# A change to a kernel

A Trainium2 kernel in raw Bass. Each change is traced through the code before it is run; then its result is given, and at the end why.

## The inputs

From the reference program:

~~~python
D_MODEL = 1024
BATCH = 1
SEQ = 512
DEPTH = 2
HEAD_DIM = 64
GM_GROUPS = 4
GM_CHUNK = 128
GM_WIDTH = GM_GROUPS * HEAD_DIM
DA_HEADS = 4
DA_QK_DIM = HEAD_DIM // 2
DA_V_DIM = HEAD_DIM
DA_QK_WIDTH = DA_HEADS * 2 * DA_QK_DIM
DA_WIDTH = DA_HEADS * DA_V_DIM
NSA_HEADS = 8
NSA_KV_GROUPS = 2
NSA_WIDTH = NSA_HEADS * HEAD_DIM
NSA_KV_WIDTH = NSA_KV_GROUPS * HEAD_DIM
CMP_LEN = 32
CMP_STRIDE = 16
CMP_HIDDEN = 256
SLC_LEN = 64
SLC_TOPK = 16
WIN = 512
FORCE_BONUS = 1000.0
Q_BLOCK = 128
SLC_Q_BLOCK = 64
D_FF = 2816
ROPE_THETA = 10000.0
EPS = 1e-6
N_MOD = 9
D_MIX = GM_WIDTH + DA_WIDTH + NSA_WIDTH
IN_WIDTHS = (GM_WIDTH, GM_WIDTH,
             DA_QK_WIDTH, DA_QK_WIDTH, DA_WIDTH,
             NSA_WIDTH, NSA_KV_WIDTH, NSA_KV_WIDTH, NSA_KV_WIDTH,
             NSA_KV_WIDTH, NSA_KV_WIDTH, NSA_KV_WIDTH, 3 * NSA_HEADS)
D_IN = 2 * GM_WIDTH + 2 * DA_QK_WIDTH + DA_WIDTH + NSA_WIDTH + 6 * NSA_KV_WIDTH + 3 * NSA_HEADS
DEPTH_2 = 1
D_MIX_2 = D_MODEL
def setup_inputs(seed=0):
    out = dict(first_inputs(seed))
    for name, value in second_inputs(seed + 1).items():
        if name != "x":
            out[name + "_2"] = value
    return out
def setup_inputs(seed=0):
    import zlib
    import numpy as np
    out = dict(_drawn_inputs(seed))
    spreads = {}
    factors = {'gm_ln_g': 5.217, 'da_lambda': 8.0, 'da_sub_g': 4.984, 'nsa_cmp_pe': 28.253}
    for name, (base, spread) in spreads.items():
        noise = np.random.default_rng([zlib.crc32(name.encode()), seed]).standard_normal(out[name].shape)
        drawn = base * np.exp(spread * noise) if base else spread * noise
        out[name] = __import__('jax').numpy.asarray(drawn.astype(out[name].dtype))
    for name, factor in factors.items():
        out[name] = (out[name] * factor).astype(out[name].dtype)
    return out
~~~

## The kernel

This version passes the check below. Parts that the changes do not touch are left out, as marked.

~~~python
import math
from contextlib import ExitStack
import numpy as np
import concourse.bass as bass
from concourse import mybir
F32 = mybir.dt.float32
U32 = mybir.dt.uint32
F32R = mybir.dt.float32r
BF16 = mybir.dt.bfloat16
ALU = mybir.AluOpType
ACT = mybir.ActivationFunctionType
X = mybir.AxisListType.X
P = 128
D = 1024
S = 512
L = 2
KD = D // P
TT = S // P
FF = 2816
KF = FF // P
HD = 64
# ... lines 22 to 27 left out
TOP = 16
PH = 8
NSEL = PH * TOP
C_IDENT, C_ONES, C_BLK, C_MASK, C_ROTD, C_ROTN = 0, 128, 256, 384, 512, 640
# ... lines 32 to 35 left out
P_BADA, P_NG, P_LNG, P_BS, P_SUBG, P_LAMV, P_PE, P_ALL = 0, 72, 96, 352, 608, 609, 737, 784
Q_CAW, Q_CAB, Q_NG, Q_NB, Q_PSC, Q_CCW, Q_L1G, Q_L1B, Q_FG, Q_ALL = 0, 62, 64, 66, 68, 70, 76, 84, 92, 112
GU, DQ, DK, NQ, KC, VC, KS, KW, NZ = 0, 2, 4, 6, 10, 12, 14, 15, 16
# ... lines 39 to 45 left out
    def add(self, ins):
        ins.then_inc(self.sem, 1)
        self.n += 1
# ... lines 49 to 58 left out
def semaphores(nc, ctx, names, stage):
    sems = {}
    for n in names.split():
        n, _, many = n.partition("*")
        own = [ctx.enter_context(nc.semaphore(f"{stage}_{n}{k}" if many else f"{stage}_{n}")) for k in range(int(many or 1))]
        sems[n] = own if many else own[0]
    return sems
def zero(sp, sems):
    for own in sems.values():
        for s in own if isinstance(own, list) else [own]:
            sp.sem_clear(s)
class Handover:
    def __init__(self):
        self.before, self.now = None, None
    def take(self, nc, stage, names):
        ctx = ExitStack()
        self.now = (ctx, semaphores(nc, ctx, names, stage))
        return self.now[1]
    def use(self, sems):
        self.now = (None, sems)
        return sems
# ... lines 80 to 85 left out
        self.before = self.now
def modulate(nc, T, link, n):
    c = slice(24 * n, 24 * n + 16)
    link(nc.vector.tensor_tensor(T.mod[:, c], T.raw[:, c], T.par[:, P_BADA + 24 * n:P_BADA + 24 * n + 16], ALU.add))
    link(nc.vector.scalar_tensor_tensor(T.gain[:, 8 * n:8 * n + 8], T.mod[:, 24 * n + 8:24 * n + 16], 1.0,
                                        T.par[:, P_NG + 8 * n:P_NG + 8 * n + 8], ALU.add, ALU.mult))
def modulate_gate(nc, T, link, n):
    c = slice(24 * n + 16, 24 * n + 24)
    link(nc.vector.tensor_tensor(T.mod[:, c], T.raw[:, c], T.par[:, P_BADA + 24 * n + 16:P_BADA + 24 * n + 24], ALU.add))
    if n != 1:
        link(nc.vector.tensor_scalar(T.mod[:, c], T.mod[:, c], 0.5, None, ALU.mult))
def mod_dot(nc, T, dve, M, row, prod, out, d):
    dve.wait_ge(M["m_dot"], d + 1)
    nc.vector.tensor_tensor_reduce(prod, row, T.crow[:, :], 1.0, 0.0, ALU.mult, ALU.add, out).then_inc(M["m_dot"], 1)
# ... lines 100 to 160 stand in the diff
                link.add(nc.vector.memset(T.eps[:, 0:1], EPS))
                link.add(nc.vector.memset(T.eps[:, 1:2], LN_EPS))
                link(nc.vector.memset(T.zero[:, :], 0.0))
                dve.wait_ge(M["lc_silu"], 1)
# ... lines 165 to 173 stand in the diff
                dve.wait_ge(M["lc_par"], 32)
                modulate(nc, T, link, 0)
        T.sems.leave()
S_SEMS = "w_in*2 w_hi w_lo w_mm "
Q_SEMS = "n_sq n_acc n_sum n_root n_rstd "
class Stream:
    def __init__(self, nc, T, M, first):
        self.nc, self.T, self.M, self.first = nc, T, M, first
    def ahead(self, sp=None, act=None, pool=None, pe=None):
        if sp is not None:
            for j in range(2):
                sp.sem_inc(self.M["w_in"][j], 32)
        if act is not None:
            act.sem_inc(self.M["w_hi"], 3)
        if pool is not None:
            pool.sem_inc(self.M["w_lo"], 5)
        if pe is not None:
            pe.sem_inc(self.M["w_mm"], 4)
    def load(self, sp, i, j):
        sp.wait_ge(self.M["w_lo"], i * 4 + j + 1)
        sp.dma_start(self.T.wraw[:, j % 2], self.T.d["wts"][self.first + i * 4 + j]).then_inc(self.M["w_in"][j % 2], 16)
    def landed(self, sp, n):
        sp.wait_ge(self.M["w_in"][n % 2], 16 * (n // 2) + 16)
    def round(self, act, i, j):
        act.wait_ge(self.M["w_in"][j % 2], i * 32 + 16 * (j // 2) + 16)
        act.wait_ge(self.M["w_mm"], i * 4 + j + 1)
        self.nc.scalar.activation(self.T.whi[:, j % 4], self.T.wraw[:, j % 2], ACT.Copy).then_inc(self.M["w_hi"], 1)
    def rest(self, pool, i, j):
        pool.wait_ge(self.M["w_hi"], i * 4 + j + 1)
        self.nc.gpsimd.tensor_tensor(self.T.wlo[:, j % 4], self.T.wraw[:, j % 2], self.T.whi[:, j % 4].bitcast(F32),
                                     ALU.subtract).then_inc(self.M["w_lo"], 1)
# ... lines 205 to 210 left out
    def slices(self, pe, i, j, out, xh, xl, k0, kt, first, last, x_split):
        pe.wait_ge(self.M["w_lo"], i * 4 + j + 3)
# ... lines 213 to 220 left out
    def pair(self, pe, out, xh, xl, x_split, n=0, done=0, order=range(KD)):
        pe.wait_ge(self.M["w_lo"], n + 4)
# ... lines 223 to 228 left out
def keep_busy(nc, T, pe, out, n, width=S):
    for _ in range(n):
        nc.tensor.matmul(out[:, 0:width], T.const[:, C_IDENT:C_IDENT + P], T.const[:, 0:width], start=True, stop=True,
                         skip_group_check=True)
class Sums:
    def __init__(self, nc, T, M, acc, sq, ps):
        self.nc, self.T, self.M, self.acc, self.sq, self.ps = nc, T, M, acc, sq, ps
    def square(self, act, o, done):
# ... lines 237 to 240 left out
        self.nc.scalar.activation(out, self.T.xT[:, o], ACT.Square).then_inc(self.M["n_sq"], 1)
    def add(self, pool, o):
        pool.wait_ge(self.M["n_sq"], o + 1)
        if o >= 2:
            pool.wait_ge(self.M["n_acc"], o - 1)
        self.nc.gpsimd.tensor_tensor(self.acc, self.acc, self.sq[:, o % 2], ALU.add).then_inc(self.M["n_acc"], 1)
    def total(self, pe):
# ... lines 248 to 250 left out
        pe.wait_ge(self.M["n_sq"], KD)
        self.nc.tensor.matmul(self.ps, ones, self.sq[:, (KD - 1) % 2], start=False, stop=True).then_inc(self.M["n_sum"], 1)
    def root(self, act):
        act.wait_ge(self.M["n_sum"], 1)
        self.nc.scalar.activation(self.T.rstd[:, :], self.ps, ACT.Sqrt, bias=self.T.eps[:, 0:1]).then_inc(self.M["n_root"], 1)
    def rstd(self, dve):
        dve.wait_ge(self.M["n_root"], 1)
        self.nc.vector.reciprocal(self.T.rstd[:, :], self.T.rstd[:, :]).then_inc(self.M["n_rstd"], 1)
N_SEMS = "n_u n_hi n_lo "
def norm_split(nc, T, M, u, hi, lo, gain, shift, act=None, dve=None):
# ... lines 261 to 284 left out
def ffn(nc, T, layer, which):
# ... lines 286 to 295 left out
    with ExitStack() as ctx:
        M = T.sems.use(T.ffn_last) if which else T.sems.take(nc, "ffn", FFN_SEMS)
# ... lines 298 to 307 left out
        c3.enter_context(nc.sbuf_tensor("f_hold" + str(which), [P, 2 * (KF - KL), S], F32R))
# ... lines 309 to 319 left out
        psN = ctx.enter_context(nc.psum_tensor("f_psN" + str(which), [P, S], F32))
# ... lines 321 to 360 left out
            def _(pool):
                W.ahead(pool=pool)
                with pool.Fori(0, KF // 2) as i:
                    W.rest(pool, i, 3)
                    for j in range(3):
                        W.rest(pool, i + 1, j)
                for o in range(KD):
                    for n in range(UP + 3 + 3 * o, UP + 6 + 3 * o):
                        W.rest(pool, n // 4, n % 4)
                    if 1 <= o < KD - 1:
                        Q.add(pool, o)
            @block.scalar
            def _(act):
                W.ahead(act=act)
                norm_split(*norm, act=act)
                def silu(i, g):
                    act.wait_ge(M["w_mm"], i * 4 + 2 * g + 5)
                    act.wait_ge(M["f_prod"], i * 2 + g + 1)
                    nc.scalar.activation(sg[:, g], ps[:, 2 * g], ACT.Silu).then_inc(M["f_silu"], 1)
                with act.Fori(0, KF // 2) as i:
                    W.round(act, i, 3)
                    silu(i, 0)
                    W.round(act, i + 1, 0)
                    W.round(act, i + 1, 1)
                    silu(i, 1)
                    W.round(act, i + 1, 2)
                if not which:
                    act.wait_ge(M["f_lam"], 1)
                    nc.scalar.activation(lt[:, 0:2], lt[:, 0:2], ACT.Exp).then_inc(M["f_exp"], 1)
                nc.scalar.activation(lt[:, 3:4], T.eps[:, 0:1], ACT.Sqrt).then_inc(M["f_pre"], 1)
                for o in range(KD):
                    for n in range(UP + 3 + 3 * o, UP + 6 + 3 * o):
                        W.round(act, n // 4, n % 4)
                    Q.square(act, o, M["f_res"])
                Q.root(act)
            @block.tensor
            def _(pe):
                W.ahead(pe=pe)
                keep_busy(nc, T, pe, ps[:, 3], 2)
                W.pair(pe, ps, hh, hl, M["n_lo"])
                for j in (2, 3):
                    W.times(pe, 0, j, ps[:, j], hh, hl)
                with pe.Fori(1, KF // 2) as i:
                    for j in range(4):
                        pe.wait_ge(M["f_prod"], i * 2 + j // 2 + 1)
                        W.times(pe, i, j, ps[:, j], hh, hl)
                for o in range(KD):
                    if o >= 2:
                        pe.wait_ge(M["f_res"], o - 1)
                    for c, (k0, kt) in enumerate(PIECES):
                        n = UP + 3 * o + c
                        hi = [ah[:, k] if k < KL else ahe[:, k - KL] for k in range(KF)]
                        lo = [al[:, k] if k < KL else ale[:, k - KL] for k in range(KF)]
                        W.slices(pe, n // 4, n % 4, psD[:, o % 2], hi, lo, k0, kt, c == 0, c == 2,
                                 M["f_act"] if o == 0 else None)
                Q.total(pe)
                keep_busy(nc, T, pe, psD[:, 0], 9, 256)
# ... lines 418 to 421 left out
                dve.sem_inc(M["m_dot"], 1)
# ... lines 423 to 488 left out
def proj_mix(nc, T, layer):
    with ExitStack() as ctx:
        M = T.sems.take(nc, "proj_mix", N_SEMS + S_SEMS + "n_h p_rope p_wt p_tmm p_tout z_act z_dve "
                                "r_w r_rot r_t1 r_rope r_ch r_var r_root r_tri r_vn r_gelu r_sq r_sg r_y r_sig "
                                "c_w1 c_pe c_zero c_mm1 c_silu c_mm2 c_k c_rot")
# ... lines 494 to 498 left out
        st = sb("r_st", [P, 3, 16])
# ... lines 500 to 526 left out
        with nc.Block() as block:
            @block.sync
            def _(sp):
                T.sems.zero_before(sp)
                W.ahead(sp=sp)
                sp.dma_start(wtok, T.d["wtok"][layer]).then_inc(M["p_wt"], 16)
                W.load(sp, 1, 0)
                sp.dma_start(T.rope[:, :], T.d["rope"]).then_inc(M["p_rope"], 16)
                for n in range(5, 10):
                    W.load(sp, n // 4, n % 4)
                sp.wait_ge(M["c_pe"], 16)
                sp.dma_start(wsT, T.d["ws"][layer]).then_inc(M["r_w"], 16)
                sp.dma_start(w2, T.d["w2"][layer]).then_inc(M["r_w"], 16)
                sp.dma_start(w2d, T.d["w2d"][layer]).then_inc(M["r_w"], 16)
                sp.wait_ge(M["p_tmm"], 2 * TT)
                sp.dma_start(w1a, T.d["w1"][layer, :, 0:24]).then_inc(M["c_w1"], 16)
                sp.dma_start(w1b, T.d["w1"][layer, :, 24:32]).then_inc(M["c_w1"], 16)
                for n in range(10, PROJ_T + 4):
                    W.load(sp, n // 4, n % 4)
                for n in (2, 3):
                    W.landed(sp, PROJ_T + n)
# ... lines 548 to 583 left out
            def _(act):
# ... lines 585 to 596 left out
                for s in range(ROPE0 + 1, PROJ_T + 1):
                    z = Z_ORDER[s - 1]
                    act.wait_ge(M["w_mm"], s + 4)
                    if z >= DQ:
                        scale = 32 ** -0.5 if DQ <= z < DK else 64 ** -0.5 if NQ <= z < NQ + 4 else 1.0
# ... lines 602 to 617 left out
            def _(pe):
# ... lines 619 to 635 left out
                def compress(kv):
                    pe.wait_ge(M["c_w1"], 32)
                    pe.wait_ge(M["c_pe"], 16)
                    for a in range(2):
                        for l in range(16):
                            n = 16 * kv + l
                            w = w1a[:, n] if n < 24 else w1b[:, n - 24]
                            mm = nc.tensor.matmul(hidden[:, kv, a], w[:, a * P:(a + 1) * P],
                                                  blk[:, kv, l].rearrange("p g c -> p (g c)"),
                                                  start=kv == 0 and a == 0 and l == 0, stop=kv == 1 and a == 1 and l == 15,
                                                  skip_group_check=True)
# ... lines 647 to 784 left out
def soft_attention(nc, T):
# ... lines 786 to 790 left out
    SLOTS = 4
# ... lines 792 to 797 left out
    with ExitStack() as ctx:
        M = T.sems.take(nc, "soft_attention", "a_s a_nm a_e a_pr a_ch a_t a_te a_pv a_o "
                                "a_cs a_cm a_ce a_cp a_ct a_cte a_gate b_sq b_sum b_mean b_root b_wide b_mm b_y")
# ... lines 801 to 810 left out
        sq = sb("a_sq", [P, 2, S])
        root = sb("a_root", [P, 16])
        rstd = sb("a_rstd", [P, 16])
        den = sb("a_den", [P, 16])
        inv = sb("a_inv", [P, 16])
        nlam = sb("a_nlam", [P, 8])
        wide = sb("a_wide", [P, 16, HD])
# ... lines 818 to 824 left out
        with nc.Block() as block:
            @block.sync
            def _(sp):
                T.sems.zero_before(sp)
            @block.tensor
            def _(pe):
# ... lines 831 to 859 left out
                def values(v):
# ... lines 861 to 864 left out
                    for k in range(i + 1):
                        for b in range(1 if da else 2):
                            for r in range(2):
                                c = TD + t * P + 64 * r if da else (TVS, TVW)[b] + 64 * r
                                prob = PT[:, v % 2, r, 0, k] if da else PT[:, v % 2, b, r, k]
                                mm = nc.tensor.matmul(psO[64 * r:64 * r + 64, i * P:(i + 1) * P],
# ... lines 871 to 873 left out
                                                      skip_group_check=True)
                    if not da and i == TT - 1:
                        pe.wait_ge(M["a_cte"], t + 1)
                        mm = nc.tensor.matmul(psO[:, :], T.vcmp[:, :], ctp[:, :], start=False, stop=True,
                                              skip_group_check=True)
# ... lines 879 to 933 left out
            def _(act):
                def exps(g):
# ... lines 936 to 939 left out
                    for h in range(2):
# ... lines 941 to 943 left out
                        nc.scalar.activation(pb[:, g % SLOTS, h, 0:n], psS[:, g % 2, h, 0:n], ACT.Exp,
                                             bias=nm[:, g % SLOTS, h:h + 1], scale=1.0,
# ... lines 946 to 974 left out
            def _(dve):
# ... lines 976 to 989 left out
                def weigh(g):
# ... lines 991 to 994 left out
                    if da:
                        first = 8 * t + 2 * i + s
# ... lines 997 to 1075 left out
def out_proj(nc, T, at):
    with ExitStack() as ctx:
        M = T.sems.take(nc, "out_proj", S_SEMS + Q_SEMS + "x_hi x_lo o_res o_pre")
# ... lines 1079 to 1081 left out
        sq = ctx.enter_context(nc.sbuf_tensor("o_sq", [P, 2, S], F32))
        pre = ctx.enter_context(nc.sbuf_tensor("o_pre", [P, 16], F32))
        W = Stream(nc, T, M, at)
        ps = ctx.enter_context(nc.psum_tensor("o_ps", [P, 4, S], F32))
        psN = ctx.enter_context(nc.psum_tensor("o_psN", [P, S], F32))
# ... lines 1087 to 1089 left out
            def _(sp):
                T.sems.zero_before(sp)
                W.ahead(sp=sp)
                for n in range(4, OUT_T + 4):
                    W.load(sp, n // 4, n % 4)
                for n in (2, 3):
                    W.landed(sp, OUT_T + n)
            @block.scalar
            def _(act):
                W.ahead(act=act)
                for k in range(KD):
                    nc.scalar.activation(yh[:, k], T.y[:, k], ACT.Copy).then_inc(M["x_hi"], 1)
                W.round(act, 0, 3)
                nc.scalar.activation(pre[:, 0:1], T.eps[:, 0:1], ACT.Sqrt).then_inc(M["o_pre"], 1)
                for o in range(KD):
                    n = o + 4
                    if n < OUT_T + 3:
                        W.round(act, n // 4, n % 4)
                    Q.square(act, o, M["o_res"])
                Q.root(act)
            @block.gpsimd
            def _(pool):
                W.ahead(pool=pool)
                W.rest(pool, 0, 3)
                for o in range(KD):
                    n = o + 4
                    if n < OUT_T + 3:
                        W.rest(pool, n // 4, n % 4)
                    if 1 <= o < KD - 1:
                        Q.add(pool, o)
            @block.tensor
            def _(pe):
                W.ahead(pe=pe)
                keep_busy(nc, T, pe, ps[:, 3], 1)
                W.pair(pe, ps, yh, yl, M["x_lo"])
                for n in range(2, OUT_T):
                    if n >= 4:
                        pe.wait_ge(M["o_res"], n - 3)
                    W.times(pe, n // 4, n % 4, ps[:, n % 4], yh, yl)
                Q.total(pe)
                keep_busy(nc, T, pe, ps[:, 0], 4)
            @block.vector
            def _(dve):
                split(nc, M, T.y, yh, yl, dve)
                for o in range(KD):
                    dve.wait_ge(M["w_mm"], o + 5)
                    xt = T.xT[:, o]
                    nc.vector.scalar_tensor_tensor(xt, ps[:, o % 4], T.mod[:, o + 40:o + 41], xt, ALU.mult,
                                                   ALU.add).then_inc(M["o_res"], 1)
                Q.rstd(dve)
# ... lines 1140 to 1143 left out
def second_mix(nc, T):
# ... lines 1145 to 1151 left out
    scale = HD ** -0.5
# ... lines 1153 to 1162 left out
    with ExitStack() as ctx:
        M = T.sems.take(nc, "second_mix", S_SEMS + "x_f x_hi x_lo p_wt v_tmm z_act z_dve "
                                "v_w v_pad v_diag v_ch v_conv v_dmm v_dc v_win v_pool v_mu v_cen v_sq v_var v_root v_rcp "
                                "v_nrm v_sc v_y k_c k_s k_sig k_scan k_w k_t k_te k_pv k_o "
                                "o_res n_acc l_mu l_cen l_sq l_sum l_root l_r")
# ... lines 1168 to 1177 left out
        take = sb("k_take", [P, 2, sum(widths)])
# ... lines 1179 to 1186 left out
        first = sb("v_first", [P, 2, 16])
# ... lines 1188 to 1211 left out
        with nc.Block() as block:
            @block.sync
            def _(sp):
                T.sems.zero_before(sp)
                W.ahead(sp=sp)
                sp.dma_start(pw[:, :, :], T.d["pw"]).then_inc(M["v_w"], 16)
                for n in range(4, 8):
                    W.load(sp, n // 4, n % 4)
                sp.dma_start(wt[:, :, :], T.d["wtok2"]).then_inc(M["p_wt"], 16)
                for n in range(8, MIX_T + 4):
                    W.load(sp, n // 4, n % 4)
                for n in (2, 3):
                    W.landed(sp, MIX_T + n)
# ... lines 1225 to 1335 left out
            def _(act):
# ... lines 1337 to 1345 left out
                def odds(un):
# ... lines 1347 to 1350 left out
                    for out, sign in ((stay, -scale), (take, scale)):
                        nc.scalar.activation(out[:, hd % 2, cols], psS[:, un % 2, 0:widths[i]], ACT.Sigmoid,
                                             scale=sign).then_inc(M["k_sig"], 1)
# ... lines 1354 to 1373 left out
                for s in range(2, NZ2 + 1):
# ... lines 1375 to 1396 left out
                    if s in (13, 14):
                        a = s - 13
                        act.wait_ge(M["v_dmm"], a + 3)
                        nc.scalar.activation(y[:, 2 + a], psD[:, :], ACT.Copy,
                                             scale=q1[:, Q_PSC + a:Q_PSC + a + 1]).then_inc(M["v_dc"], 1)
# ... lines 1402 to 1418 left out
                for a in range(2):
                    act.wait_ge(M["v_nrm"], a + 1)
                    nc.scalar.activation(h[:, a], h[:, a], ACT.Silu, scale=q1[:, Q_NG + a:Q_NG + a + 1],
                                         bias=q1[:, Q_NB + a:Q_NB + a + 1]).then_inc(M["v_y"], 1)
# ... lines 1423 to 1438 left out
                def add(out, src, a, by):
                    nc.gpsimd.tensor_tensor(out[:, a, PADP:], src[:, a, PADP:], src[:, a, PADP - by:PADP + S - by],
                                            ALU.add).then_inc(M["v_win"], 1)
# ... lines 1442 to 1468 left out
            def _(dve):
# ... lines 1470 to 1502 left out
                for s in range(3, NZ2 + 1):
# ... lines 1504 to 1539 left out
                    if s == 11:
# ... lines 1541 to 1543 left out
                        for n, rows, a in parts:
                            inv = T.const[rows, C_INVC + 16 * a:C_INVC + 16 * a + 16]
# ... lines 1546 to 1550 left out
                        for n, rows, a in parts:
                            nc.vector.tensor_tensor(pooled[rows, a, 0:16], first[rows, a], pin[rows, a, PADP:PADP + 16],
                                                    ALU.subtract).then_inc(M["v_pool"], 1)
# ... lines 1554 to 1567 left out
                    if s == 15:
                        dve.wait_ge(M["v_mu"], 1)
                        for a in range(2):
                            nc.vector.tensor_tensor(h[:, a], h[:, a], psD[:, :], ALU.subtract).then_inc(M["v_cen"], 1)
# ... lines 1572 to 1574 left out
                nc.vector.reciprocal(T.rstd[:, :], T.rstd[:, :]).then_inc(M["v_rcp"], 1)
                out(1)
                dve.wait_ge(M["v_rcp"], 1)
                for a in range(2):
                    nc.vector.tensor_tensor(h[:, a], h[:, a], T.rstd[:, :], ALU.mult).then_inc(M["v_nrm"], 1)
# ... lines 1580 to 1587 left out
                for k in range(KD):
                    nc.vector.tensor_tensor(T.xT[:, k], T.xT[:, k], psD[:, :], ALU.subtract).then_inc(M["l_cen"], 1)
                dve.wait_ge(M["l_root"], 1)
                nc.vector.reciprocal(T.rstd[:, :], T.rstd[:, :]).then_inc(M["l_r"], 1)
        T.sems.leave()
def choose(nc, T, B, link, dve, M, n):
# ... lines 1594 to 1603 left out
    nc.vector.tensor_scalar(B["dif"], B["best"], B["best"][:, 0:1], None, ALU.subtract).then_inc(M["h_dif"], 1)
# ... lines 1605 to 1608 left out
    iota = T.const[:, C_IOTA:C_IOTA + TOP].unsqueeze(1).to_broadcast(full)
    for m in range(2):
        link.add(nc.vector.tensor_tensor(eq[:, m], B["partf"][:, m].unsqueeze(2).to_broadcast(full), iota,
                                         ALU.is_equal))
    link.wait()
    for m in range(2):
        link.add(nc.vector.tensor_tensor(eq[:, m], eq[:, m], B["ti"][:, m].unsqueeze(1).to_broadcast(full),
# ... lines 1616 to 1621 left out
    dve.wait_ge(M["h_exp"], n + 1)
    link(nc.vector.tensor_reduce(B["sum"], B["dif"], X, ALU.add))
    link(nc.vector.reciprocal(B["sum"], B["sum"]))
    link(nc.vector.tensor_scalar(T.gates[:, n], B["dif"], B["sum"], None, ALU.mult))
    dve.sem_inc(M["h_pick"], 1)
SLOTS_OWN = 4
def peer(nc, T):
    NQ2 = 2 * PH
    GROUPS = TT * PH
    FIRST, PAIR, FOUR = 24, 2, 4
    LOW, TOPS, SPARE, OWN = 5, 4, 2, SLOTS_OWN
# ... lines 1633 to 1645 stand in the diff
        dot, wgt, diag, aid = T.dot, T.wgt, T.diag, T.aid
        rest, st, mv = T.rest, T.st, T.mv
        tmp = q
        lnp = keys[:, :, :].rearrange("p n k -> p (n k)").rearrange("p (a d) -> p a d", a=2)
        r = q[:, :, :].rearrange("p n t -> p (n t)")
        spare = T.xT[:, :, :].rearrange("p (s k) t -> p s (k t)", k=4)
        early = [T.own[:, i] for i in range(OWN)] + [spare[:, i] for i in range(SPARE)]
        late = [T.low[:, i] for i in range(LOW)] + [T.top[:, i] for i in range(TOPS)] + early
        slots = late
        slot_of = [LOW + TOPS + j % EARLY if j < FIRST else (j - FIRST) % len(late) for j in range(TOTAL)]
# ... lines 1656 to 1661 left out
        psF = ctx.enter_context(nc.psum_tensor("g_psF", [P, 2, 2, S], F32))
        psQ = ctx.enter_context(nc.psum_tensor("e_psQ", [P, 2, S], F32))
        psS = ctx.enter_context(nc.psum_tensor("e_psS", [P, 2, S], F32))
        psX = psF[:, 1]
        ident = T.const[:, C_IDENT:C_IDENT + P]
        def landed(eng, j):
            eng.wait_ge(M["g_uv"][slot_of[j]], 16 * turn_of[j] + 16)
        with nc.Block() as block:
            @block.sync
            def _(sp):
                T.sems.zero_before(sp)
                W.ahead(sp=sp)
                for n in range(4, NQ2):
                    W.load(sp, n // 4, n % 4)
                    if n == 5:
# ... lines 1677 to 1686 stand in the diff
                def gather(j):
                    pool.wait_ge(M["h_pick"], j // TOP + 1)
                    if earlier[j] is not None:
                        pool.wait_ge(M["g_mm"], earlier[j] + 1)
                    elif j < FIRST:
                        if slot_of[j] >= LOW + TOPS + OWN:
                            pool.wait_ge(M["e_x"], 2 * TT)
                            pool.wait_ge(M["x_lo"], KD)
                    else:
                        pool.wait_ge(M["w_mm"], NQ2 + 4)
                    nc.gpsimd.indirect_dma_start(
                        slots[slot_of[j]], None, T.d["uv"],
                        bass.IndirectOffsetOnAxis(ap=T.idx[:, j // TOP, j % TOP:j % TOP + 1], axis=0)
                    ).then_inc(M["g_uv"][slot_of[j]], 16)
                for n in (3, 4, 5, 6, 7):
                    W.rest(pool, n // 4, n % 4)
                for j in range(EARLY):
                    gather(j)
                for n in range(SLOT0, NQ2):
                    if n + 3 < NQ2:
                        W.rest(pool, (n + 3) // 4, (n + 3) % 4)
                    if n > SLOT0:
                        for j in range(EARLY + PAIR * (n - SLOT0 - 1), min(EARLY + PAIR * (n - SLOT0), FIRST)):
                            gather(j)
                for j in range(FIRST, TOTAL):
                    gather(j)
            @block.tensor
            def _(pe):
# ... lines 1715 to 1726 left out
                def turn(n):
                    t, half = divmod(n, 2)
                    pe.wait_ge(M["x_n"], 4 * half + 4)
                    if n >= 2:
                        pe.wait_ge(M["e_xo"], n - 1)
                    for k in range(4):
                        mm = nc.tensor.transpose(psX[:, half, k * P:(k + 1) * P],
                                                 T.xT[:, 4 * half + k, t * P:(t + 1) * P], ident)
# ... lines 1735 to 1738 left out
                def own_row(t):
                    if t >= 2:
                        pe.wait_ge(M["g_cp"], t - 1)
                    pe.wait_ge(M["e_xo"], 2 * TT)
                    for c in range(2):
                        nc.tensor.matmul(psF[:, t % 2, c], aid[:, :], xtok[:, t, c * S:(c + 1) * S], start=True,
                                         stop=False, skip_group_check=True)
                def experts(s):
                    j0, size = sets[s]
                    for k in range(size):
                        j = j0 + k
                        t = j // (PH * TOP)
                        if j % (PH * TOP) == 0:
                            own_row(t)
                        landed(pe, j)
                        pe.wait_ge(M["g_diag"], j + 1)
                        for c in range(2):
# ... lines 1756 to 1761 stand in the diff
                W.pair(pe, psQ, xh, xl, M["x_lo"])
                pe.wait_ge(M["g_al"], 1)
                turn(0)
                turn(1)
                scores(0)
                scores(1)
                for n in range(2, NQ2 + 1):
                    if n < NQ2:
# ... lines 1770 to 1777 left out
                for s in range(NQ2 - SLOT0, len(sets)):
                    experts(s)
            @block.scalar
            def _(act):
                W.ahead(act=act)
                def query(n):
# ... lines 1784 to 1786 left out
                    nc.scalar.activation(q[:, n % 2], psQ[:, n % 2], ACT.Copy).then_inc(M["e_q"], 1)
                def keep(n):
                    act.wait_ge(M["e_top"], n + 1)
                    nc.scalar.activation(scores_kept[:, n], psS[:, n % 2, 2 * P:4 * P], ACT.Copy).then_inc(M["e_sv"], 1)
                def turned(n):
                    t, half = divmod(n, 2)
                    act.wait_ge(M["e_x"], n + 1)
                    nc.scalar.activation(xtok[:, t, half * S:(half + 1) * S], psX[:, half], ACT.Copy).then_inc(M["e_xo"], 1)
                def exponents(n):
                    act.wait_ge(M["h_dif"], n + 1)
                    nc.scalar.activation(B["dif"], B["dif"], ACT.Exp).then_inc(M["h_exp"], 1)
                def weights(s):
                    j0, size = sets[s]
                    act.wait_ge(M["g_dot"], j0 + size)
                    nc.scalar.activation(dot[:, s % 4, 0:size], dot[:, s % 4, 0:size],
                                         ACT.Gelu_apprx_tanh).then_inc(M["g_gelu"], 1)
                    act.wait_ge(M["g_w"], s + 1)
                    if s >= 4:
                        act.wait_ge(M["g_mm"], sum(sets[s - 4]))
                    for k in range(size):
                        nc.scalar.activation(diag[:, s % 4, k], ident, ACT.Copy,
                                             scale=wgt[:, s % 4, k:k + 1]).then_inc(M["g_diag"], 1)
                for k in range(KD):
                    act.wait_ge(M["x_t"], k + 1)
                    nc.scalar.activation(T.xT[:, k], tmp[:, k % 2], ACT.Identity,
                                         scale=T.q1[:, Q_L1G + k:Q_L1G + k + 1],
                                         bias=T.q1[:, Q_L1B + k:Q_L1B + k + 1]).then_inc(M["x_n"], 1)
                    act.wait_ge(M["x_n"], k + 1)
                    nc.scalar.activation(xh[:, k], T.xT[:, k], ACT.Copy).then_inc(M["x_hi"], 1)
# ... lines 1816 to 1837 left out
                        exponents(CHOSEN[n])
                for n in range(FIRST // TOP, GROUPS):
                    if n + 2 < GROUPS:
                        exponents(n + 2)
                    for i, s in enumerate(fours(n)):
                        weights(s)
                        if i == 1 and n % PH == 0 and n >= PH:
                            act.wait_ge(M["g_st"], n // PH)
# ... lines 1846 to 1851 stand in the diff
                def best(n, ts, sc):
                    at = [t * NQ2 + n for t in ts]
                    for i, m in enumerate(at):
                        link.add(nc.vector.max(T.topv[:, m, 0:8], sc[i]))
                    link.wait()
                    for i, m in enumerate(at):
                        link.add(nc.vector.match_replace(rest[:, i], T.topv[:, m, 0:8], sc[i], -3e38))
                    for i, m in enumerate(at):
# ... lines 1860 to 1876 left out
                def dots(s):
                    j0, size = sets[s]
                    if j0 == 0:
                        dve.wait_ge(M["e_xo"], 2 * TT)
                    for k in range(size):
                        j = j0 + k
                        u = slots[slot_of[j]][:, 0:D]
                        landed(dve, j)
                        nc.vector.tensor_tensor_reduce(u, u, xtok[:, j // (PH * TOP)], 1.0, 0.0, ALU.mult, ALU.add,
                                                       dot[:, s % 4, k:k + 1]).then_inc(M["g_dot"], 1)
                def gated(s):
                    j0, size = sets[s]
                    dve.wait_ge(M["g_gelu"], s + 1)
                    if s >= 4:
                        dve.wait_ge(M["g_diag"], sum(sets[s - 4]))
                    nc.vector.tensor_tensor(wgt[:, s % 4, 0:size], dot[:, s % 4, 0:size],
                                            T.gates[:, j0 // TOP, j0 % TOP:j0 % TOP + size], ALU.mult).then_inc(M["g_w"], 1)
                def final(t):
                    dve.wait_ge(M["g_mm"], PH * TOP * (t + 1))
                    if t == 0:
                        dve.wait_ge(M["g_ln"], 16)
                    else:
                        dve.wait_ge(M["g_out"], 16 * t)
                    for c in range(2):
                        link.add(nc.vector.bn_stats(st[:, c], psF[:, t % 2, c]))
                    link.wait()
                    nc.vector.bn_aggr(mv[:, 0:2], st[:, :, :]).then_inc(M["g_st"], 1)
                    dve.wait_ge(M["g_rt"], t + 1)
                    link(nc.vector.reciprocal(mv[:, 3:4], mv[:, 2:3]))
                    for c in range(2):
                        nc.vector.tensor_scalar(r[:, c * S:(c + 1) * S], psF[:, t % 2, c], mv[:, 0:1], mv[:, 3:4],
                                                ALU.subtract, ALU.mult).then_inc(M["g_ch"], 1)
                    dve.wait_ge(M["g_ch"], 2 * t + 2)
# ... lines 1910 to 1915 stand in the diff
                            dve.wait_ge(M["x_n"], k - 1)
                        nc.vector.tensor_tensor(tmp[:, k % 2], T.xT[:, k], T.rstd[:, :], ALU.mult).then_inc(M["x_t"], 1)
                    if k:
                        dve.wait_ge(M["x_hi"], k)
                        nc.vector.tensor_tensor(xl[:, k - 1], T.xT[:, k - 1], xh[:, k - 1].bitcast(F32),
                                                ALU.subtract).then_inc(M["x_lo"], 1)
                nc.vector.tensor_scalar(aid[:, :], ident, ALPHA, None, ALU.mult).then_inc(M["g_al"], 1)
                fresh(0)
# ... lines 1924 to 1932 left out
                for n in range(FIRST // TOP, GROUPS):
                    if n + 2 < GROUPS:
                        choose(nc, T, B, link, dve, M, n + 2)
                    for i, s in enumerate(fours(n)):
                        dots(s)
                        u = 2 * (n - FIRST // TOP) + i
                        if i < 2 and u < 2 * NQ2:
                            kept(u)
# ... lines 1941 to 1947 stand in the diff
    T = Tensors()
    T.d = d
    T.sems = Handover()
    with ExitStack() as ctx:
        sb = lambda n, s: ctx.enter_context(nc.sbuf_tensor(n, s, F32))
        T.const = sb("const", [P, C_ALL])
        T.xT = sb("xT", [P, KD, S])
        T.q1 = sb("q1", [P, Q_ALL])
        T.eps = sb("eps", [P, 16])
        T.zero = sb("zero", [P, P])
        with ExitStack() as cw:
            T.wraw = cw.enter_context(nc.sbuf_tensor("wraw", [P, 2, D], F32))
            T.whi = cw.enter_context(nc.sbuf_tensor("whi", [P, 4, D], F32R))
            T.wlo = cw.enter_context(nc.sbuf_tensor("wlo", [P, 4, D], F32R))
            T.rstd = cw.enter_context(nc.sbuf_tensor("rstd", [P, S], F32))
            first_block(nc, T)
            second_mix(nc, T)
            with ExitStack() as c2:
                s2 = lambda n, s, t=F32: c2.enter_context(nc.sbuf_tensor(n, s, t))
                T.xtok = s2("xtok", [P, TT, D])
                T.kept = s2("e_kept", [P, 2 * PH, 2 * P])
                T.own = s2("g_own", [P, SLOTS_OWN, 2 * D])
# ... lines 1970 to 1972 left out
                T.topv = s2("topv", [P, 2 * TT * PH, TOP])
                T.topi = s2("topi", [P, 2 * TT * PH, TOP], U32)
                T.idx = s2("idx", [P, TT * PH, TOP], U32)
# ... lines 1976 to 1995 left out
        T.low = sb("g_low", [P, 5, 2 * D])
        sb("g_hold", [P, S + TT * D + 4096 + SLOTS_OWN * 2 * D + 2048 + 2048 + 1024 + 3072 + 256 + 128 + small])
        T.top = sb("g_top", [P, 4, 2 * D])
        peer(nc, T)
def first_block(nc, T):
    with ExitStack() as c1:
        s1 = lambda n, s: c1.enter_context(nc.sbuf_tensor(n, s, F32))
        T.crow = s1("crow", [P, D])
        T.par = s1("par", [P, P_ALL])
        T.mod = s1("mod", [P, 80])
        T.gain = s1("gain", [P, 32])
        T.raw = s1("raw", [P, 112])
        T.lam = s1("lam", [P, 16])
        T.ffn_last = semaphores(nc, c1, FFN_SEMS, "ffn_last")
        first_modulation(nc, T)
        with nc.Block() as block:
            @block.sync
            def _(sp):
                T.sems.zero_before(sp)
        T.sems.use(T.ffn_last)
        T.sems.leave()
# ... lines 2017 to 2031 left out
def constants():
# ... lines 2033 to 2041 left out
    for at, cos, sin, half in ((C_ROTD, C_COSD, C_SIND, 16), (C_ROTN, C_COSN, C_SINN, 32)):
        inv = np.float32(10000.0) ** (-np.arange(half, dtype=np.float32) / np.float32(half))
# ... lines 2044 to 2073 left out
def layouts(i):
# ... lines 2075 to 2080 left out
    par = np.zeros((L, P, P_ALL), np.float32)
    for l in range(L):
# ... lines 2083 to 2087 left out
        par[l, :, P_SUBG] = np.tile(i["da_sub_g"][l], 2)
# ... lines 2089 to 2114 left out
                stream.append(tiles(i["w_in"][l], zc)[list(Z_ORDER)])
# ... lines 2116 to 2153 left out
~~~

## The check

Each version is built for the chip and then run in the instruction-level simulator with its race detector on. The run must end, and the outputs must be finite and agree with the reference within bounds. A version can fail by a data race, a semaphore race, a deadlock, NaN or inf, wrong values, a read of memory that it has not written, or a refusal by the build. The simulator fills memory that was never written with NaN and refuses most reads of bytes that still belong to an earlier tile. The race detector takes semaphore waits and drains, with what follows from them, as order. Queue order serves between TensorE's matmuls and transposes, except in the row-tile case below; on another engine it does not order a compute instruction's write after an earlier compute instruction's read, whatever the distance. It also counts as data races, when nothing orders them, two engines on one PSUM bank and 32-partition quadrant, reads included; two matmuls from different row tiles of one tiling mode into one bank and quadrant; and two Pool instructions in which different Q7 cores both read or both write the same 16 partitions, the cores being counted from each operand's start partition. A wait on an engine's compute instruction covers its earlier compute instructions. Most reads of SBUF or PSUM bytes last written under another tensor's name are refused, padding included.

## Change 1, to the kernel above

~~~diff
--- before.py
+++ after.py
@@ -100,61 +100,74 @@
 def first_modulation(nc, T):
     ROWS = 8
     with ExitStack() as ctx:
-        M = T.sems.take(nc, "first", "lc_c lc_silu lc_const lc_x lc_par m_row*8 m_dot m_ch n_sq n_sum n_root n_rstd "
-                                "w_in*2 w_hi w_lo")
+        M = T.sems.take(nc, "first", "lc_c lc_silu lc_const lc_x*2 lc_par m_row*8 m_dot m_ch m_pre n_sq n_sum n_root n_rstd n_wide n_copy "
+                                "w_in*4 w_hi w_lo")
         wrow = ctx.enter_context(nc.sbuf_tensor("m0_wrow", [P, ROWS, 2, D], F32))
         prod = ctx.enter_context(nc.sbuf_tensor("m0_prod", [P, D], F32))
         sq = ctx.enter_context(nc.sbuf_tensor("m0_sq", [P, 2, S], F32))
+        wide = ctx.enter_context(nc.sbuf_tensor("m0_wide", [P, TT, P], F32))
+        third = ctx.enter_context(nc.sbuf_tensor("m0_third", [P, D], F32))
+        pre = ctx.enter_context(nc.sbuf_tensor("m0_pre", [P, 16], F32))
         psN = ctx.enter_context(nc.psum_tensor("m0_psN", [P, S], F32))
+        psB = ctx.enter_context(nc.psum_tensor("m0_psB", [P, S], F32))
+        raws = [T.wraw[:, 0], T.wraw[:, 1], third[:, :]]
+        root, inv = T.eps[:, 4:8], T.eps[:, 8:12]
         with nc.Block() as block:
             @block.sync
             def _(sp):
                 sp.dma_start(T.crow[:, :], T.d["c"]).then_inc(M["lc_c"], 16)
                 for j in range(ROWS):
-                    if j == 2:
-                        sp.dma_start(T.xT[:, :, :], T.d["xT"]).then_inc(M["lc_x"], 16)
+                    if j == 3:
+                        sp.dma_start(T.const[:, :], T.d["const"]).then_inc(M["lc_const"], 16)
                     if j == 4:
-                        sp.dma_start(T.const[:, :], T.d["const"]).then_inc(M["lc_const"], 16)
-                    if j == 6:
-                        for n in range(2):
-                            sp.dma_start(T.wraw[:, n], T.d["wts"][n]).then_inc(M["w_in"][n], 16)
-                        sp.dma_start(T.par[:, :], T.d["par"][0]).then_inc(M["lc_par"], 16)
+                        for n in range(3):
+                            sp.dma_start(raws[n], T.d["wts"][n]).then_inc(M["w_in"][n], 16)
+                    if j == 5:
+                        for a in range(2):
+                            sp.dma_start(T.xT[:, 4 * a:4 * a + 4], T.d["xT"][:, 4 * a:4 * a + 4]).then_inc(M["lc_x"][a], 16)
                     sp.dma_start(wrow[:, j], T.d["ada"][0, j]).then_inc(M["m_row"][j], 16)
+                sp.dma_start(T.par[:, :], T.d["par"][0]).then_inc(M["lc_par"], 16)
                 sp.dma_start(T.q1[:, :], T.d["q1"]).then_inc(M["lc_par"], 16)
-                for n in (2, 3):
-                    sp.wait_ge(M["w_lo"], n - 1)
-                    sp.dma_start(T.wraw[:, n % 2], T.d["wts"][n]).then_inc(M["w_in"][n % 2], 16)
-                sp.wait_ge(M["w_in"][1], 32)
+                sp.wait_ge(M["w_lo"], 2)
+                sp.dma_start(T.wraw[:, 1], T.d["wts"][3]).then_inc(M["w_in"][3], 16)
+                sp.wait_ge(M["w_in"][3], 16)
             @block.scalar
             def _(act):
                 act.wait_ge(M["lc_c"], 16)
                 nc.scalar.activation(T.crow[:, :], T.crow[:, :], ACT.Silu).then_inc(M["lc_silu"], 1)
-                act.wait_ge(M["lc_x"], 16)
+                for n in range(3):
+                    act.wait_ge(M["w_in"][n], 16)
+                    nc.scalar.activation(T.whi[:, n], raws[n], ACT.Copy).then_inc(M["w_hi"], 1)
+                act.wait_ge(M["m_ch"], 3)
+                nc.scalar.activation(pre[:, 0:1], T.eps[:, 0:1], ACT.Sqrt).then_inc(M["m_pre"], 1)
                 for k in range(KD):
+                    act.wait_ge(M["lc_x"][k // 4], 16)
                     if k >= 2:
                         act.wait_ge(M["n_sum"], k - 1)
                     nc.scalar.activation(sq[:, k % 2], T.xT[:, k], ACT.Square).then_inc(M["n_sq"], 1)
                 act.wait_ge(M["n_sum"], KD)
-                act.wait_ge(M["m_ch"], 3)
-                nc.scalar.activation(T.rstd[:, :], psN[:, :], ACT.Sqrt, bias=T.eps[:, 0:1]).then_inc(M["n_root"], 1)
-                for n in range(3):
-                    act.wait_ge(M["w_in"][n % 2], 16 * (n // 2) + 16)
-                    nc.scalar.activation(T.whi[:, n], T.wraw[:, n % 2], ACT.Copy).then_inc(M["w_hi"], 1)
-            @block.gpsimd
-            def _(pool):
-                for n in range(3):
-                    pool.wait_ge(M["w_hi"], n + 1)
-                    nc.gpsimd.tensor_tensor(T.wlo[:, n], T.wraw[:, n % 2], T.whi[:, n].bitcast(F32),
-                                            ALU.subtract).then_inc(M["w_lo"], 1)
+                nc.scalar.activation(root, psN[:, 0:TT], ACT.Sqrt, bias=T.eps[:, 0:1]).then_inc(M["n_root"], 1)
+                act.wait_ge(M["n_wide"], 1)
+                nc.scalar.activation(T.rstd[:, :], psN[:, :], ACT.Copy).then_inc(M["n_copy"], 1)
             @block.tensor
             def _(pe):
                 pe.wait_ge(M["lc_const"], 16)
+                keep_busy(nc, T, pe, psB, 12)
                 for k in range(KD):
                     pe.wait_ge(M["n_sq"], k + 1)
-                    nc.tensor.matmul(psN[:, :], T.const[:, C_ONES:C_ONES + P], sq[:, k % 2], start=k == 0,
-                                     stop=k == KD - 1).then_inc(M["n_sum"], 1)
+                    for t in range(TT):
+                        mm = nc.tensor.matmul(psN[:, t:t + 1], sq[:, k % 2, t * P:(t + 1) * P],
+                                              T.const[:, C_ONES:C_ONES + 1], start=k == 0 and t == 0,
+                                              stop=k == KD - 1 and t == TT - 1, skip_group_check=True)
+                    mm.then_inc(M["n_sum"], 1)
+                    keep_busy(nc, T, pe, psB, 1, P)
+                pe.wait_ge(M["n_rstd"], 2)
+                for t in range(TT):
+                    mm = nc.tensor.matmul(psN[:, t * P:(t + 1) * P], wide[:, t], T.const[:, C_IDENT:C_IDENT + P],
+                                          start=True, stop=True, skip_group_check=True)
+                mm.then_inc(M["n_wide"], 1)
                 pe.wait_ge(M["m_dot"], 2 * ROWS)
-                keep_busy(nc, T, pe, psN, 2)
+                keep_busy(nc, T, pe, psB, 3)
             @block.vector
             def _(dve):
                 link = Chain(dve, M["m_ch"])
@@ -165,9 +178,16 @@
                 dve.sem_inc(M["m_dot"], 1)
                 for d in range(2 * ROWS):
                     j = d // 2
-                    if d == 2 * ROWS - 2:
+                    if d == 8:
+                        for n in range(3):
+                            dve.wait_ge(M["w_hi"], n + 1)
+                            nc.vector.tensor_tensor(T.wlo[:, n], raws[n], T.whi[:, n].bitcast(F32),
+                                                    ALU.subtract).then_inc(M["w_lo"], 1)
+                    if d == 12:
                         dve.wait_ge(M["n_root"], 1)
-                        nc.vector.reciprocal(T.rstd[:, :], T.rstd[:, :]).then_inc(M["n_rstd"], 1)
+                        nc.vector.reciprocal(inv, root).then_inc(M["n_rstd"], 1)
+                        dve.wait_ge(M["n_rstd"], 1)
+                        nc.vector.tensor_copy(wide[:, :, :], inv.unsqueeze(2).to_broadcast([P, TT, P])).then_inc(M["n_rstd"], 1)
                     dve.wait_ge(M["m_row"][j], 16)
                     mod_dot(nc, T, dve, M, wrow[:, j, d % 2], prod[:, :], T.raw[:, d:d + 1], d)
                 dve.wait_ge(M["m_dot"], 2 * ROWS + 1)
@@ -1633,13 +1653,14 @@
     EARLY = OWN + SPARE
     SLOT0 = 5
     TOTAL = GROUPS * TOP
-    sets = [(j, PAIR) for j in range(0, FIRST, PAIR)] + [(j, FOUR) for j in range(FIRST, TOTAL, FOUR)]
+    sets = ([(j, PAIR) for j in range(0, FIRST, PAIR)] + [(j, FOUR) for j in range(FIRST, TOTAL - TOP, FOUR)]
+            + [(j, 1) for j in range(TOTAL - TOP, TOTAL)])
     ASETS = FIRST // PAIR
     CHOSEN = {9: 1, 13: 2}
     fours = lambda n: [s for s in range(ASETS, len(sets)) if sets[s][0] // TOP == n]
     with ExitStack() as ctx:
         M = T.sems.take(nc, "peer", S_SEMS + f"x_t x_n x_hi x_lo e_keys e_q e_sc e_sv e_top e_ch e_x e_xo g_uv*{LOW + TOPS + EARLY} "
-                                "g_dot g_gelu g_w g_diag g_mm g_ln g_al g_ch g_st g_cp g_rt g_fin g_out h_dif h_exp h_pick")
+                                "g_dot g_gelu g_w g_diag g_mm g_ln g_al g_ch g_st g_cp g_rt g_fin g_out g_end g_row h_dif h_exp h_pick")
         W = Stream(nc, T, M, L * LAYER_T + MIX_T)
         B, xtok = T.B, T.xtok
         xh, xl, keys, q, scores_kept = T.xh, T.xl, T.keys, T.q, T.kept
@@ -1677,10 +1698,13 @@
                         sp.dma_start(keys[:, :, :], T.d["keys"]).then_inc(M["e_keys"], 16)
                 sp.wait_ge(M["e_sc"], NQ2)
                 sp.dma_start(lnp, T.d["ln2"]).then_inc(M["g_ln"], 16)
-                for t in range(TT):
+                for t in range(TT - 1):
                     sp.wait_ge(M["g_fin"], t + 1)
                     sp.dma_start(T.d["out"][t], r).then_inc(M["g_out"], 16)
-                sp.wait_ge(M["g_out"], 16 * TT)
+                for c in range(2):
+                    sp.wait_ge(M["g_fin"], TT + c)
+                    sp.dma_start(T.d["out"][TT - 1, :, c * S:(c + 1) * S], r[:, c * S:(c + 1) * S]).then_inc(M["g_out"], 16)
+                sp.wait_ge(M["g_out"], 16 * (TT + 1))
             @block.gpsimd
             def _(pool):
                 W.ahead(pool=pool)
@@ -1756,6 +1780,8 @@
                             mm = nc.tensor.matmul(psF[:, t % 2, c], diag[:, s % 4, k],
                                                   slots[slot_of[j]][:, D + c * S:D + (c + 1) * S], start=False,
                                                   stop=j % (PH * TOP) == PH * TOP - 1, skip_group_check=True)
+                            if j == TOTAL - 1 and c == 0:
+                                mm.then_inc(M["g_end"], 1)
                         mm.then_inc(M["g_mm"], 1)
                 for n in range(3):
                     nc.tensor.matmul(psS[:, 1], ident, T.const[:, 0:S], start=True, stop=True)
@@ -1846,6 +1872,9 @@
                             nc.scalar.activation(mv[:, 2:3], mv[:, 1:2], ACT.Sqrt, bias=T.eps[:, 1:2]).then_inc(M["g_rt"], 1)
                 act.wait_ge(M["g_st"], TT)
                 nc.scalar.activation(mv[:, 2:3], mv[:, 1:2], ACT.Sqrt, bias=T.eps[:, 1:2]).then_inc(M["g_rt"], 1)
+                act.wait_ge(M["g_row"], 1)
+                nc.scalar.activation(r[:, S:2 * S], psF[:, (TT - 1) % 2, 1], ACT.Identity, bias=mv[:, 2:3],
+                                     scale=mv[:, 3:4]).then_inc(M["g_row"], 1)
             @block.vector
             def _(dve):
                 link = Chain(dve, M["e_ch"])
@@ -1910,6 +1939,27 @@
                     dve.sem_inc(M["g_cp"], 1)
                     link(nc.vector.tensor_tensor(r, r, lnp[:, 0], ALU.mult))
                     nc.vector.tensor_tensor(r, r, lnp[:, 1], ALU.add).then_inc(M["g_fin"], 1)
+                def last_final():
+                    t = TT - 1
+                    dve.wait_ge(M["g_out"], 16 * t)
+                    dve.wait_ge(M["g_end"], 1)
+                    link.add(nc.vector.bn_stats(st[:, 0], psF[:, t % 2, 0]))
+                    dve.wait_ge(M["g_mm"], TOTAL)
+                    link(nc.vector.bn_stats(st[:, 1], psF[:, t % 2, 1]))
+                    nc.vector.bn_aggr(mv[:, 0:2], st[:, :, :]).then_inc(M["g_st"], 1)
+                    dve.wait_ge(M["g_rt"], t + 1)
+                    link(nc.vector.reciprocal(mv[:, 3:4], mv[:, 2:3]))
+                    nc.vector.scalar_tensor_tensor(mv[:, 2:3], mv[:, 0:1], -1.0, mv[:, 3:4], ALU.mult,
+                                                   ALU.mult).then_inc(M["g_row"], 1)
+                    for c in range(2):
+                        half = r[:, c * S:(c + 1) * S]
+                        if c == 0:
+                            link(nc.vector.tensor_scalar(half, psF[:, t % 2, 0], mv[:, 0:1], mv[:, 3:4],
+                                                         ALU.subtract, ALU.mult))
+                        else:
+                            dve.wait_ge(M["g_row"], 2)
+                        link(nc.vector.tensor_tensor(half, half, lnp[:, 0, c * S:(c + 1) * S], ALU.mult))
+                        nc.vector.tensor_tensor(half, half, lnp[:, 1, c * S:(c + 1) * S], ALU.add).then_inc(M["g_fin"], 1)
                 for k in range(KD + 1):
                     if k < KD:
                         if k >= 2:
@@ -1941,7 +1991,7 @@
                         gated(s)
                         if i == 1 and n % PH == 0 and n >= PH:
                             final(n // PH - 1)
-                final(TT - 1)
+                last_final()
 class Tensors:
     pass
 def build(nc, d):
~~~

### Trace

1. Hunks in order.
 - Semaphores of "first": `lc_x*2`, `m_pre`, `n_wide`, `n_copy`, `w_in*4`. New SBUF `wide`, `third`, `pre`; new PSUM `psB`; `root`/`inv` in `T.eps` columns 4:8 and 8:12.
 - sync: three weight chunks in `raws`, const at j=3, xT in two halves at j=5, par after the rows, chunk 3 into `wraw[:, 1]`.
 - scalar: rounding first, Sqrt preload, a [P,4] root, a Copy of psN to `T.rstd`. The gpsimd block goes.
 - tensor: column sums per token into psN[:, 0:4], a broadcast by identity, fillers into psB.
 - vector: split at d=8, reciprocal and widening at d=12.
 - peer: last 16 experts as sets of one; `g_end`, `g_row`; output row 3 stored as two halves; ACT normalises half 1; `last_final`.

2. Space and names. `third` is 4 KiB, `wide` 4*128*4 = 2 KiB, `pre` 64 bytes. With `wrow` at 64 KiB, `prod` 4, `sq` 4, xT 16, wraw/whi/wlo 40, and small tensors, this stage is far from 208 KiB. psN and psB are one 2 KiB bank each. `third` is first written by its DMA, `wide` by DVE, `pre` by ACT and never read. Closed.

3. Weight chunks. ACT waits `w_in[n]` >= 16 on three separate semaphores, then writes whi[0..2], `w_hi` 1, 2, 3. At d=8 DVE waits `w_hi` n+1 and writes wlo[0..2], `w_lo` 1, 2, 3. Can chunk 3 land on wraw[:, 1] while chunk 1 is still read? Its readers are ACT n=1 (`w_hi` 2) and DVE n=1 (`w_lo` 2); `sp.wait_ge(M["w_lo"], 2)` follows DVE, which had waited for ACT. Ordered. The next stage's `ahead` supplies `w_hi` 3, `w_lo` 5 and 32 on each `w_in`, and `round(0, 3)` reads wraw[:, 1], which holds chunk 3. The layout agrees. DVE may read SBUF and write F32R here, as `xl` is written on DVE in peer.

4. Removed gpsimd block. Its waits were on `w_hi`; DVE repeats them. Chunk 2's split used to finish with no wait in this block and was consumed later by PE, so the passing kernel's order between stages rests on the block's end; ACT's final `n_copy` likewise ends inside its block.

5. Sums. k=0: t=0 has start, clearing the bits of psN's bank on all four quadrants (128 output partitions); t=1..3 meet clear bits and overwrite. k=1..7 add. The Trainium skill's PSUM page states this rule: the first start in a bank clears it and later groups on disjoint columns overwrite. Fillers go to psB, so no start intervenes in psN. Output [token, 1] = sum over p of sq[p, token] times a column of `C_ONES`; the old use needed the same mean on every output row, so one column suffices. `n_sum` rises once per k on t=3. k=2 waits `n_sum` >= 1, k=7 waits 6: sq[:, k % 2] is free each time.

6. Broadcast. ACT waits `n_sum` 8, reads psN[:, 0:4], adds eps from column 0 (memset, covered by `m_ch` 3) and writes `root`. DVE waits `n_root`, writes `inv` (`n_rstd` 1), waits it, copies a [P,4,128] broadcast (`n_rstd` 2). PE waits 2. Is PE's overwrite of psN ordered after ACT's read? ACT -> n_root -> DVE -> n_rstd -> PE: yes. out[m, n] = sum over p of wide[p, t, m] * ident[p, n] = inv of token n, so psN becomes rstd on every partition. The fourth matmul raises `n_wide`; PE completes in order, so ACT's Copy sees all four. The last fillers touch psB only, so there is no shared bank with that Copy.

7. Cycle check in this stage. DVE's memsets precede `lc_silu`, so ACT's `m_ch` 3 is met. DVE at d=8 needs only DMA and ACT rounding; at d=12 needs ACT's root, which needs PE and xT. sync issues all those loads before its first wait, `w_lo` 2. PE waits DVE only after its sums. No cycle. `lc_par` still totals 32, waited in full by DVE.

8. Sets. TOTAL = 512: 12 pairs, (496-24)/4 = 118 fours, 16 singles, 146 in all. `fours(31)` is s=130..145; `fours(1)` has two. s=134 waits `sum(sets[130])` = 497 in `g_diag` and `g_mm`, which are counted per expert; s=130 waits `sum(sets[126])` = 484. Does dots(134) overwrite dot slot 2 while gated(130) reads it? ACT waits `g_w` 131 before diag(130), then issues gelu(131), `g_gelu` 132; DVE waits that in gated(131), before dots(134). The chain depends on set indices, not sizes. The middle case s=60 follows the same chain. `kept(u)` is limited by i < 2, and `final` fires at i == 1 for n = 8, 16, 24 as before. Gathers depend on `earlier[j]`, by expert, so they are untouched.

9. `g_end`. At j=511, c=0 raises `g_end`; c=1 raises `g_mm` to 512. DVE then reads psF[:, 1, 0] while PE may write psF[:, 1, 1]: S*4 = 2048 bytes apart, another bank. Earlier writes to the first bank are covered, since matmuls complete in order. bn_stats of half 1 waits `g_mm` 512.

10. `last_final`, t=3. It waits `g_out` 48 before any write to r. bn_aggr overwrites mv[:, 0:2] after final(2) waited for its `g_ch` readers. `g_st` 4 -> ACT sqrt -> `g_rt` 4 -> reciprocal (link waits for it) -> mv[:, 2:3] = -mean*rstd, `g_row` 1. The reciprocal had finished reading that column. ACT computes psF*rstd - mean*rstd into r[:, 512:1024], `g_row` 2; arithmetic matches subtract-then-multiply. Meanwhile DVE reads psF[:, 1, 0], a different bank. Can `g_row` >= 2 come early? Only one DVE increment and one ACT increment exist, the second after the first. ACT's write of r is after the DMA reads through DVE's `g_out` wait.

11. Stores. `g_fin`: 3 from final(0..2), then 4 and 5; sync waits 4 and 5. The two half stores read disjoint bytes, and DVE's writes to half 1 miss store 0's source. `g_out` ends at 80 = 16*5, the final wait. `g_cp` is needed only to 2 by own_row(3), supplied by final(0) and final(1).

12. Weighing. No step leaves an open fault. The riskiest new access is ACT's read of psF[:, 1, 1] into r; `act.wait_ge(M["g_row"], 1)` closes it, since DVE's increment lies behind `g_mm` 512 and `g_out` 48. What remains is unprinted code such as other uses of eps columns 4:12. The forecast is a pass.

Verdict before the run: it passes the check (chance of passing: 88 in 100).

### Result

The version passed the check. It also gave the right result on a Trainium2 chip.

## Why change 1 passed

A near version failed with a semaphore race:

~~~text
SemaphoreRace: Activation (I-77) waits for semaphore $152 first_w_in0 >= 16, which can be met by SP (I-58) (incremented it to 16) and also by SP (I-60) (incremented it to 32): on hardware the wait may pass after either.
~~~

From that version to this one:

~~~diff
--- before.py
+++ after.py
@@ -101,6 +101,6 @@
     ROWS = 8
     with ExitStack() as ctx:
-        M = T.sems.take(nc, "first", "lc_c lc_silu lc_const lc_x lc_par m_row*8 m_dot m_ch m_pre n_sq n_sum n_root n_rstd n_wide n_copy "
-                                "w_in*2 w_hi w_lo")
+        M = T.sems.take(nc, "first", "lc_c lc_silu lc_const lc_x*2 lc_par m_row*8 m_dot m_ch m_pre n_sq n_sum n_root n_rstd n_wide n_copy "
+                                "w_in*4 w_hi w_lo")
         wrow = ctx.enter_context(nc.sbuf_tensor("m0_wrow", [P, ROWS, 2, D], F32))
         prod = ctx.enter_context(nc.sbuf_tensor("m0_prod", [P, D], F32))
@@ -122,14 +122,14 @@
                     if j == 4:
                         for n in range(3):
-                            sp.dma_start(raws[n], T.d["wts"][n]).then_inc(M["w_in"][n % 2], 16)
+                            sp.dma_start(raws[n], T.d["wts"][n]).then_inc(M["w_in"][n], 16)
                     if j == 5:
                         for a in range(2):
-                            sp.dma_start(T.xT[:, 4 * a:4 * a + 4], T.d["xT"][:, 4 * a:4 * a + 4]).then_inc(M["lc_x"], 16)
+                            sp.dma_start(T.xT[:, 4 * a:4 * a + 4], T.d["xT"][:, 4 * a:4 * a + 4]).then_inc(M["lc_x"][a], 16)
                     sp.dma_start(wrow[:, j], T.d["ada"][0, j]).then_inc(M["m_row"][j], 16)
                 sp.dma_start(T.par[:, :], T.d["par"][0]).then_inc(M["lc_par"], 16)
                 sp.dma_start(T.q1[:, :], T.d["q1"]).then_inc(M["lc_par"], 16)
                 sp.wait_ge(M["w_lo"], 2)
-                sp.dma_start(T.wraw[:, 1], T.d["wts"][3]).then_inc(M["w_in"][1], 16)
-                sp.wait_ge(M["w_in"][1], 32)
+                sp.dma_start(T.wraw[:, 1], T.d["wts"][3]).then_inc(M["w_in"][3], 16)
+                sp.wait_ge(M["w_in"][3], 16)
             @block.scalar
             def _(act):
@@ -137,10 +137,10 @@
                 nc.scalar.activation(T.crow[:, :], T.crow[:, :], ACT.Silu).then_inc(M["lc_silu"], 1)
                 for n in range(3):
-                    act.wait_ge(M["w_in"][n % 2], 16 * (n // 2) + 16)
+                    act.wait_ge(M["w_in"][n], 16)
                     nc.scalar.activation(T.whi[:, n], raws[n], ACT.Copy).then_inc(M["w_hi"], 1)
                 act.wait_ge(M["m_ch"], 3)
                 nc.scalar.activation(pre[:, 0:1], T.eps[:, 0:1], ACT.Sqrt).then_inc(M["m_pre"], 1)
                 for k in range(KD):
-                    act.wait_ge(M["lc_x"], 16 * (k // 4) + 16)
+                    act.wait_ge(M["lc_x"][k // 4], 16)
                     if k >= 2:
                         act.wait_ge(M["n_sum"], k - 1)
~~~

The easiest place to break was the weight loads in `first_modulation`: three DMAs are now issued back to back at `j == 4`, with no wait between them. This version gives each its own semaphore, `.then_inc(M["w_in"][n], 16)`, and `act.wait_ge(M["w_in"][n], 16)` can be met by one DMA alone.

In the near version chunks 0 and 2 shared `w_in[n % 2]`. The message names it: `first_w_in0 >= 16` can be met by SP (I-58) and also by SP (I-60). ACT could then round `raws[0]` before it had landed. The Trainium skill's DMA page gives the rule: two DMAs in flight on one semaphore can fill each other's count. Before the change, chunk 2 was issued only after `sp.wait_ge(M["w_lo"], n - 1)`, behind ACT's wait for chunk 0; that kept sharing safe.

The near version shares `lc_x` between the two xT halves in the same way; `lc_x*2` separates them. The message does not name that pair, so a fault there is likely, not run alone. Chunk 3 waits `w_lo` 2, which lies behind the waits for chunks 0 and 1, so its own `w_in[3]` was not what removed the reported race. Simulator and chip both passed.

The trace in hindsight. The forecast was right. Step 3 decided it: "ACT waits `w_in[n]` >= 16 on three separate semaphores". It recorded the fact without saying what sharing would cost, and no step tests the two `lc_x` halves. Recounted: 12 + 118 + 16 = 146 sets, `sum(sets[130])` = 497, `sum(sets[126])` = 484, final `g_out` 16*5 = 80. Steps 3 and 8 rest partly on left-out lines: the next stage's start, `earlier` and `kept`. Step 12's doubt about eps columns 4:12 is settled for this run by the pass.

To carry over. When a change issues several DMAs without a wait between them, check that each wait's semaphore can be raised to its value only by the DMAs that it counts; a semaphore shared safely while a wait separated the loads may cease to be safe.
